# Rework of the modulation prologue: fp32 staging and on-engine casts of the adaLN weights, a batched head normalisation, and a four-matrix first conv chunk

A Trainium2 kernel in raw Bass for eight cores, reviewed for correctness before it was run.

## The reference

~~~python
import jax, jax.numpy as jnp
from jax import lax
import numpy as np
D_MODEL = 1024
BATCH = 32
SEQ = 2048
DEPTH = 1
CHUNK = 64
EXPAND = 2
E_TOTAL = EXPAND * D_MODEL
E_POOL = E_TOTAL // 2
E_CONV = E_TOTAL // 2
POOL_WINDOWS = (2, 4, 8, 16)
N_POOL_GROUPS = len(POOL_WINDOWS)
POOL_GROUP = E_POOL // N_POOL_GROUPS
CONV_K = 3
N_BRANCHES = 2
RMS_EPS = 1e-6
IN_SPLITS = (E_POOL, E_POOL,
             E_CONV, E_CONV, E_CONV, E_CONV,
             D_MODEL, D_MODEL)
IN_WIDTH = sum(IN_SPLITS)
kernel_name = "hybrid_pool_shortconv_gated_merge_adaln"
def rmsnorm(x, g):
    xf = x.astype(jnp.float32)
    r = lax.rsqrt(jnp.mean(xf * xf, axis=-1, keepdims=True) + RMS_EPS)
    return (xf * r).astype(x.dtype) * g
def split_cols(z):
    idx = np.cumsum(IN_SPLITS)[:-1].tolist()
    return jnp.split(z, idx, axis=-1)
def multiscale_pool_residual(u, pool_w):
    b, s, _ = u.shape
    uf = u.astype(jnp.float32)
    cs = jnp.pad(jnp.cumsum(uf, axis=1), ((0, 0), (1, 0), (0, 0)))
    pos = jnp.arange(1, s + 1, dtype=jnp.float32)
    groups = []
    for gi, w in enumerate(POOL_WINDOWS):
        sl = slice(gi * POOL_GROUP, (gi + 1) * POOL_GROUP)
        c_g = cs[:, :, sl]
        lagged = jnp.pad(c_g, ((0, 0), (w, 0), (0, 0)))[:, : s + 1]
        wsum = c_g[:, 1:] - lagged[:, 1:]
        cnt = jnp.minimum(pos, float(w))[None, :, None]
        groups.append(wsum / cnt - uf[:, :, sl])
    pooled = jnp.stack(groups, axis=2)
    mixed = jnp.einsum("bsgi,gio->bsgo", pooled, pool_w.astype(jnp.float32))
    return mixed.reshape(b, s, E_POOL).astype(u.dtype)
def causal_depthwise_conv(v, k, bias):
    s = v.shape[1]
    vp = jnp.pad(v, ((0, 0), (CONV_K - 1, 0), (0, 0)))
    out = bias
    for j in range(CONV_K):
        out = out + vp[:, j:j + s] * k[j]
    return out
def setup_inputs(seed: int = 0) -> dict:
    key = jax.random.key(seed)
    ks = jax.random.split(key, 16)
    f32 = jnp.float32
    nrm = lambda k, shape, sc: jax.random.normal(k, shape, f32) * sc
    return {
        "x": nrm(ks[0], (BATCH, SEQ, D_MODEL), 1.0),
        "c": nrm(ks[1], (BATCH, D_MODEL), 1.0),
        "ada_w": nrm(ks[2], (DEPTH, D_MODEL, 3 * D_MODEL), 0.2 * D_MODEL ** -0.5),
        "ada_b": nrm(ks[3], (DEPTH, 3 * D_MODEL), 0.02),
        "norm_g": 1.0 + nrm(ks[4], (DEPTH, D_MODEL), 0.05),
        "w_in": nrm(ks[5], (DEPTH, D_MODEL, IN_WIDTH), D_MODEL ** -0.5),
        "b_in": nrm(ks[6], (DEPTH, IN_WIDTH), 0.02),
        "pool_w": nrm(ks[7], (DEPTH, N_POOL_GROUPS, POOL_GROUP, POOL_GROUP), POOL_GROUP ** -0.5),
        "pool_scale": 1.0 + nrm(ks[8], (DEPTH, E_POOL), 0.1),
        "conv_w": nrm(ks[9], (DEPTH, CONV_K, E_CONV), CONV_K ** -0.5),
        "conv_b": nrm(ks[10], (DEPTH, E_CONV), 0.02),
        "w_out_a": nrm(ks[11], (DEPTH, E_POOL, D_MODEL), E_POOL ** -0.5),
        "w_out_b": nrm(ks[12], (DEPTH, E_CONV, D_MODEL), E_CONV ** -0.5),
        "w_o": nrm(ks[13], (DEPTH, D_MODEL, D_MODEL), D_MODEL ** -0.5),
        "final_g": 1.0 + nrm(ks[14], (D_MODEL,), 0.05),
    }
def reference(x, c, ada_w, ada_b, norm_g, w_in, b_in, pool_w, pool_scale,
              conv_w, conv_b, w_out_a, w_out_b, w_o, final_g):
    c_act = jax.nn.silu(c)
    for l in range(DEPTH):
        mod = c_act @ ada_w[l] + ada_b[l]
        shift, scale, gate = jnp.split(mod, 3, axis=-1)
        h = rmsnorm(x, norm_g[l]) * (1.0 + scale[:, None, :]) + shift[:, None, :]
        z = h @ w_in[l] + b_in[l]
        a_v, a_g, b_B, b_C, b_v, b_g, m_a, m_b = split_cols(z)
        y_a = multiscale_pool_residual(a_v, pool_w[l]) * pool_scale[l] * jax.nn.silu(a_g)
        o_a = y_a @ w_out_a[l]
        y_b = b_B * causal_depthwise_conv(b_C * b_v, conv_w[l], conv_b[l]) * jax.nn.silu(b_g)
        o_b = y_b @ w_out_b[l]
        merged = jax.nn.sigmoid(m_a) * o_a + jax.nn.sigmoid(m_b) * o_b
        x = x + gate[:, None, :] * (merged @ w_o[l])
    return rmsnorm(x, final_g)
~~~

## The kernel before

This version passed the check below.

Parts that the change does not touch are left out, as marked.

~~~python
import numpy as np
from contextlib import ExitStack
import concourse.bass as bass
import concourse.mybir as mybir
from concourse.bass_utils import run_bass_kernel_spmd
F32 = mybir.dt.float32
BF16 = mybir.dt.bfloat16
I32 = mybir.dt.int32
AF = mybir.ActivationFunctionType
ALU = mybir.AluOpType
D = 1024
SEQ = 2048
NCORES = 8
TP = 1024
NWS = 72
NSLOT = 8
EPS = 1e-6
WINDOWS = (2, 4, 8, 16)
class Buf:
    __slots__ = ("name", "w", "r")
    def __init__(self, name):
        self.name = name
        self.w = None
        self.r = {}
class Prog:
    ENGS = ("pe", "act", "dve", "pool", "sp")
    def __init__(self, nc, stack):
# ... lines 28 to 33 left out
        for e in ("pe", "act", "dve", "pool"):
            self.esem[e] = stack.enter_context(nc.semaphore("s_" + e))
# ... lines 36 to 68 left out
    def op(self, eng, fn, reads=(), writes=()):
        waits = self._waits(eng, reads, writes)
        self.cnt[eng] += 1
        tok = (("e", eng), self.cnt[eng])
        self.q[eng].append((fn, waits, ("e", eng), 1))
        self._mark(tok, reads, writes)
        return tok
    def dma(self, eng, semname, fn, reads=(), writes=()):
        if semname not in self.dsem:
            self.dsem[semname] = self.stack.enter_context(self.nc.semaphore("d_" + semname))
# ... lines 79 to 82 left out
        if prev > 0 and self.known[eng].get(s, 0) < prev:
            self.known[eng][s] = prev
            waits.append((s, prev))
        self.dcnt[semname] += 16
        tok = (s, self.dcnt[semname])
        self.q[eng].append((fn, waits, s, 16))
        self._mark(tok, reads, writes)
        return tok
    def final_wait(self, eng):
        waits = [(("d", n), v) for n, v in self.dcnt.items() if v > 0]
        self.q[eng].append((None, waits, None, 0))
    def _sem(self, s):
        kind, name = s
        return self.esem[name] if kind == "e" else self.dsem[name]
    def emit(self):
        nc = self.nc
        with nc.Block() as block:
            def run(engname):
                def body(e):
                    for fn, waits, s, inc in self.q[engname]:
                        for (ws, wv) in waits:
                            e.wait_ge(self._sem(ws), wv)
                        if fn is None:
                            continue
                        ins = fn(e)
                        ins.then_inc(self._sem(s), inc)
                return body
            block.tensor(run("pe"))
            block.scalar(run("act"))
            block.vector(run("dve"))
            block.gpsimd(run("pool"))
            block.sync(run("sp"))
def build_nc(nseq):
    NT = nseq * SEQ
    NPASS = NT // TP
    nc = bass.Bass("TRN2", target_bir_lowering=False)
    dt_in = lambda n, sh: nc.dram_tensor(n, sh, F32, kind="ExternalInput").ap()
    x_d = dt_in("x", [NT, D])
    xt_d = dt_in("xT", [8, 128, NT])
    cT_d = dt_in("cT", [128, 8 * nseq])
    ws_d = dt_in("ws", [NWS, 128, 1024])
    wvt_d = dt_in("wvt", [128, 8192])
    adaw_d = dt_in("adaw", [8, 128, 2048])
    adag_d = dt_in("adag", [128, 8192])
    wo_d = dt_in("wo", [128, 8192])
    pw_d = dt_in("pw", [128, 2048])
    cv_d = dt_in("cvec", [128, 136])
    bc_d = dt_in("bcv", [2, 1024])
    y_d = nc.dram_tensor("y", [NT, D], F32, kind="ExternalOutput").ap()
    wb_d = nc.dram_tensor("wb", [NWS + 8, 128, 1024], BF16, kind="Internal").ap()
    rs_d = nc.dram_tensor("rs", [NPASS, 1024], F32, kind="Internal").ap()
    gd_d = nc.dram_tensor("gd", [nseq, 1024], BF16, kind="Internal").ap()
    with ExitStack() as st:
        P = Prog(nc, st)
        sbt = lambda n, sh, dt: st.enter_context(nc.sbuf_tensor("sb_" + n, sh, dt))
        pst = lambda n, sh, dt: st.enter_context(nc.psum_tensor("ps_" + n, sh, dt))
        bufs = lambda n, k: [Buf("%s%d" % (n, i)) for i in range(k)]
        hT = [sbt("hT%d" % i, [128, 8, TP], BF16) for i in range(2)]
        ya = sbt("ya", [128, 8, TP], BF16)
        yb = sbt("yb", [128, 8, TP], BF16)
        mg = sbt("mg", [128, 8, TP], BF16)
        wsl = [sbt("wsl%d" % i, [128, 8, 128], BF16) for i in range(NSLOT)]
        wo = sbt("wo", [128, 8, 1024], BF16)
        gbc = sbt("gbc", [128, 1024], BF16)
        fgbc = sbt("fgbc", [128, 1024], F32)
        cvec = sbt("cvec", [128, 136], F32)
        ident = sbt("ident", [128, 128], BF16)
        cT = sbt("cT", [128, 8 * nseq], F32)
        scb = sbt("scb", [128, 8, nseq], BF16)
        mod = sbt("mod", [128, 8, nseq], F32)
# ... lines 153 to 159 left out
        XT = [sbt("xt%d" % i, [128, 1024], F32) for i in range(2)]
        XF = [sbt("xf%d" % i, [128, 1024], F32) for i in range(2)]
        rb = sbt("rb", [128, 1024], F32)
        XNB = [rb[:, i * 512:(i + 1) * 512].bitcast(BF16) for i in range(2)]
        junk = sbt("junk", [128, 1024], BF16)
        NXN = 4
        XN = [sbt("xn%d" % i, [128, 1024], F32) for i in range(NXN)]
        stat = sbt("stat", [128, 3, 8], F32)
        nwt = sbt("nwt", [128, 32], F32)
        T1 = [sbt("t1_%d" % i, [128, TP], F32) for i in range(2)]
        T2 = [sbt("t2_%d" % i, [128, TP], F32) for i in range(2)]
        T3 = [sbt("t3_%d" % i, [128, TP], F32) for i in range(2)]
        V = [sbt("v_%d" % i, [128, TP + 2], F32) for i in range(2)]
        U = [sbt("u_%d" % i, [128, TP + 16], F32) for i in range(2)]
        SA = sbt("sa", [128, TP + 16], F32)
        SB = sbt("sb", [128, TP + 16], F32)
# ... lines 176 to 179 left out
        NZ = 4
        Z = [pst("z%d" % i, [128, 1024], F32) for i in range(NZ)]
        bZ = bufs("z", NZ)
        bhT = [bufs("hT0_", 8), bufs("hT1_", 8)]
        braw = bufs("raw", 8)
        bya = bufs("ya", 8)
        byb = bufs("yb", 8)
        bmg = bufs("mg", 8)
        bws = bufs("ws", NSLOT)
        bwb = bufs("wb", NWS + 8)
        bwv = bufs("wv", 8)
        brs = bufs("rs", NPASS)
        bgd = Buf("gd")
        bada = bufs("ada", 8)
        badz = bufs("adz", 2)
        bwvt = bufs("wvt", 4)
        badg = bufs("adg", 4)
        bconst = Buf("const")
        bident = Buf("ident")
        bcT = Buf("cT")
        bscb = Buf("scb")
        bab1 = Buf("ab1")
        bfg = Buf("fg")
        bcv = Buf("cvec")
        bbf = Buf("bfold")
        bbv = Buf("bvb")
        bwo = bufs("wo", 8)
        bmod = bufs("mod", 8)
        bgbc = Buf("gbc")
        bXT = bufs("xt", 2)
        bXF = bufs("xf", 2)
        brb = Buf("rb")
        bXNB = bufs("xnb", 2)
        bjunk = Buf("junk")
        bXN = bufs("xn", NXN)
        bst = bufs("stat", 3)
        bnwp = bufs("nwp", 2)
        bnwt = bufs("nwt", 2)
        bT1 = bufs("t1_", 2)
        bT2 = bufs("t2_", 2)
# ... lines 220 to 235 left out
        def steps(p):
            conv = [("conv", j) for j in range(8)]
            pool = [("pool", i) for i in range(8)]
            if p == 0:
                out = conv[0:3] + [("fold", 0)]
                for i in range(8):
                    out.append(pool[i])
                    out += conv[i + 3:i + 4]
                return out
            return [s for i in range(8) for s in (pool[i], conv[i])]
        def weights_of(step):
            kind, i = step
            if kind == "conv":
                return [("z", 24 + i), ("z", 32 + i), ("z", 40 + i), ("z", 16 + i)]
            if kind == "pool":
                return [("f", i), ("f", i + 1)] if i % 2 == 0 else [("z", 7 + i), ("z", 8 + i)]
            return []
        def weights_in(p):
            out = [w for s in steps(p) for w in weights_of(s)]
            for j in range(8):
                out += [("a", j), ("z", 48 + j), ("b", j), ("z", 56 + j)]
            return out
        order = [w for w in weights_in(0) if w[0] != "f"]
        place = {w: n for n, w in enumerate(order)}
        for c in range(8):
            place[("f", c)] = NWS + c
        stream = [(p, w) for p in range(NPASS) for w in weights_in(p) if p > 0 or w[0] != "f"]
        first = len(order)
        extras = []
        def issue_w(n):
            if n >= len(stream):
                return
            slot = n % NSLOT
            at = place[stream[n][1]]
            dst = wsl[slot]
            if n < first:
                P.dma("pool", "w%d" % slot,
                      lambda e: e.dma_start(out=dst[:].rearrange("p k n -> p (k n)"), in_=ws_d[at]),
                      writes=[bws[slot]])
            else:
                P.dma("sp", "v%d" % slot,
                      lambda e: e.dma_start(out=dst[:].rearrange("p k n -> p (k n)"), in_=wb_d[at]),
                      reads=[bwb[at]], writes=[bws[slot]])
            if extras:
                extras.pop(0)()
        def keep_w(n):
            if n >= first:
                return
            slot = n % NSLOT
            at = place[stream[n][1]]
            P.dma("sp", "k%d" % slot,
                  lambda e: e.dma_start(out=wb_d[at], in_=wsl[slot][:].rearrange("p k n -> p (k n)")),
                  reads=[bws[slot]], writes=[bwb[at]])
        later = []
        def after(steps_on, fn):
            later.append([steps_on, fn])
        def tick():
            due = [f for f in later if f[0] <= 1]
            rest = [f for f in later if f[0] > 1]
            later[:] = rest
            for f in rest:
                f[0] -= 1
            for f in due:
                f[1]()
        stage = [(XT[0], bXT[0]), (XT[1], bXT[1]), (T1[0], bT1[0]), (T1[1], bT1[1]),
                 (T2[0], bT2[0]), (T2[1], bT2[1]), (T3[0], bT3[0]), (T3[1], bT3[1])]
        adat = [(ya if m < 4 else yb)[:].rearrange("p k n -> p (k n)")[:, (m % 4) * 2048:(m % 4 + 1) * 2048]
                .rearrange("p (k s n) -> p k s n", k=8, s=2) for m in range(8)]
        zrot = {"n": 0}
        wpos = {"n": 0}
        tcnt = {"n": 0}
        def next_z():
            i = zrot["n"] % NZ
            zrot["n"] += 1
            return i
        def next_t():
            ti = tcnt["n"] % 2
            tcnt["n"] += 1
            return ti
        def take_w(p, expect):
            n = wpos["n"]
            assert stream[n] == (p, expect), (stream[n], p, expect)
            keep_w(n)
            wpos["n"] += 1
            return n
        def mm_chunk(e, zb, w, src):
            ins = None
            for k in range(8):
                for sblk in range(2):
                    ins = e.matmul(Z[zb][:, sblk * 512:(sblk + 1) * 512], w[:, k, :],
                                   src[:, k, sblk * 512:(sblk + 1) * 512], start=(k == 0), stop=(k == 7))
            return ins
        def z_mm(p, zc):
            own = p == 0 and zc < 8
            zb = next_z()
            hb = p % 2
            if own:
                w = hT[1][:, zc, :].rearrange("p (k n) -> p k n", k=8)
                P.op("pe", lambda e: mm_chunk(e, zb, w, hT[hb]), reads=[bwv[zc]] + bhT[hb], writes=[bZ[zb]])
                return zb
            n = take_w(p, ("f" if zc < 8 else "z", zc))
            slot = n % NSLOT
            P.op("pe", lambda e: mm_chunk(e, zb, wsl[slot], hT[hb]), reads=[bws[slot]] + bhT[hb], writes=[bZ[zb]])
            issue_w(n + NSLOT)
            return zb
        def o_mm(p, kind, j, ysb, bysb):
            n = take_w(p, (kind, j))
            slot = n % NSLOT
            zb = next_z()
            P.op("pe", lambda e: mm_chunk(e, zb, wsl[slot], ysb), reads=[bws[slot]] + bysb, writes=[bZ[zb]])
            issue_w(n + NSLOT)
            return zb
        def rstd(ss, out, breads, bout):
            P.op("dve", lambda e: e.tensor_scalar(out=ss, in0=ss, scalar1=1.0 / D, scalar2=EPS,
                                                  op0=ALU.mult, op1=ALU.add), reads=breads, writes=breads)
            k = ss.shape[1]
            P.op("pool", lambda e: e.tensor_tensor(out=out, in0=ss, in1=mhalf[:, 0:k], op=ALU.pow),
                 reads=breads + [bconst], writes=[bout])
        def load_ada(m):
            P.dma("pool", "ada%d" % m,
                  lambda e: e.dma_start(out=adat[m].rearrange("p k s n -> p (k s n)"), in_=adaw_d[m]),
                  writes=[bada[m]])
        def head():
            P.dma("act", "s0", lambda e: e.dma_start(out=cvec[:], in_=cv_d), writes=[bcv])
            P.dma("act", "s1", lambda e: e.dma_start(out=cT[:], in_=cT_d), writes=[bcT])
            for t in range(8):
                buf, bb = stage[t]
                P.dma("sp", "xs%d" % t,
                      lambda e, buf=buf, t=t: e.dma_start(out=buf[:], in_=x_d[t * 128:(t + 1) * 128, :]),
                      writes=[bb])
            P.op("pool", lambda e: e.memset(mhalf[:], -0.5), writes=[bconst])
            P.op("pool", lambda e: e.memset(ident[:], 0.0), writes=[bident])
            P.op("pool", lambda e: e.affine_select(out=ident[:], in_=ident[:], pattern=[[-1, 128]],
                                                   compare_op=ALU.not_equal, fill=1.0, base=0, channel_multiplier=1),
                 reads=[bident], writes=[bident])
            P.op("pool", lambda e: e.iota(invi[:], pattern=[[1, 16]], base=1, channel_multiplier=0),
                 writes=[btfix])
            load_ada(0)
            for n in range(3):
                issue_w(n)
            P.op("act", lambda e: e.activation(out=scb[:].rearrange("p k b -> p (k b)"), in_=cT[:], func=AF.Silu),
                 reads=[bcT], writes=[bscb])
            P.op("dve", lambda e: e.tensor_copy(out=invc[:], in_=invi[:]), reads=[btfix], writes=[bconst])
            P.op("dve", lambda e: e.reciprocal(out=invc[:], in_=invc[:]), reads=[bconst], writes=[bconst])
            P.op("dve", lambda e: e.tensor_scalar(out=ab1[:], in0=cvec[:, 8:16], scalar1=1.0, scalar2=None,
                                                  op0=ALU.add), reads=[bcv], writes=[bab1])
            P.op("dve", lambda e: e.tensor_copy(out=bvb[:], in_=cvec[:, 32:40]), reads=[bcv], writes=[bbv])
            def front(t):
                buf, bb = stage[t]
                s = t % 2
                P.op("act", lambda e: e.activation(out=junk[:], in_=buf[:], func=AF.Square,
                                                   accum_out=nwt[:, 8 * s:8 * s + 1]),
                     reads=[bb], writes=[bjunk, bnwp[s]])
                rstd(nwt[:, 8 * s:8 * s + 1], nwt[:, 8 * s + 1:8 * s + 2], [bnwp[s]], bnwt[s])
            def back(t):
                buf, bb = stage[t]
                s = t % 2
                xnb = XNB[s]
                P.op("dve", lambda e: e.tensor_scalar(out=xnb, in0=buf[:], scalar1=nwt[:, 8 * s + 1:8 * s + 2],
                                                      scalar2=None, op0=ALU.mult),
                     reads=[bb, bnwt[s]], writes=[bXNB[s]])
                zb = next_z()
                PT = Z[zb][:, 0:512].bitcast(BF16).rearrange("p (f t) -> p f t", t=128)
                def tr(e):
                    ins = None
                    for fc in range(8):
                        ins = e.transpose(PT[:, fc, :], xnb[:, fc * 128:(fc + 1) * 128], ident[:])
                    return ins
                P.op("pe", tr, reads=[bXNB[s], bident], writes=[bZ[zb]])
                dst = hT[0][:, :, t * 128:(t + 1) * 128]
                if s == 0:
                    P.op("dve", lambda e: e.tensor_copy(out=dst, in_=PT), reads=[bZ[zb]], writes=[braw[t]])
                else:
                    P.op("act", lambda e: e.activation(out=dst, in_=PT, func=AF.Copy),
                         reads=[bZ[zb]], writes=[braw[t]])
            front(0)
            for t in range(8):
                if t + 1 < 8:
                    front(t + 1)
                if t == 3:
                    for m in range(1, 8):
                        load_ada(m)
                    for n in range(3, NSLOT):
                        issue_w(n)
                back(t)
        def head_z():
            ns = [take_w(0, w) for w in (("z", 24), ("z", 32), ("z", 40))]
            zbs = [next_z() for _ in ns]
            za = next_z()
            def ada(m):
                q = m % 2
                ps = Z[za][:, q * 512:q * 512 + 2 * nseq].rearrange("p (s b) -> p s b", s=2)
                def mm(e):
                    ins = None
                    for s in range(2):
                        for k in range(8):
                            ins = e.matmul(ps[:, s, :], adat[m][:, k, s, :], scb[:, k, :],
                                           start=(k == 0), stop=(k == 7))
                    return ins
                P.op("pe", mm, reads=[bada[m], bscb], writes=[badz[q]] + ([bZ[za]] if m < 2 else []))
                P.op("dve", lambda e: e.tensor_scalar(out=mod[:, m, :], in0=ps[:, 0, :], scalar1=cvec[:, m:m + 1],
                                                      scalar2=None, op0=ALU.add),
                     reads=[badz[q], bZ[za], bcv], writes=[bmod[m]])
                P.op("dve", lambda e: e.tensor_scalar(out=Asc[:, m, :], in0=ps[:, 1, :], scalar1=ab1[:, m:m + 1],
                                                      scalar2=cvec[:, 24 + m:25 + m], op0=ALU.add, op1=ALU.mult),
                     reads=[badz[q], bZ[za], bcv, bab1], writes=[bmod[m]])
                P.op("dve", lambda e: e.tensor_scalar(out=hT[0][:, m, :], in0=hT[0][:, m, :],
                                                      scalar1=Asc[:, m, 0:1], scalar2=mod[:, m, 0:1],
                                                      op0=ALU.mult, op1=ALU.add),
                     reads=[bmod[m]] + braw, writes=[bhT[0][m]])
            def zk(m):
                def mm(e):
                    ins = None
                    for n, zb in zip(ns, zbs):
                        for sblk in range(2):
                            ins = e.matmul(Z[zb][:, sblk * 512:(sblk + 1) * 512], wsl[n % NSLOT][:, m, :],
                                           hT[0][:, m, sblk * 512:(sblk + 1) * 512], start=(m == 0), stop=(m == 7))
                    return ins
                P.op("pe", mm, reads=[bws[n % NSLOT] for n in ns] + [bhT[0][m]], writes=[bZ[z] for z in zbs])
            ada(0)
            for m in range(8):
                if m + 1 < 8:
                    ada(m + 1)
                zk(m)
            extras.append(lambda: P.dma(
                "pool", "spw", lambda e: e.dma_start(out=pw.rearrange("p g k n -> p (g k n)"), in_=pw_d),
                writes=[bSA]))
            for g in range(4):
                extras.append(lambda g=g: P.dma(
                    "pool", "swv%d" % g,
                    lambda e: e.dma_start(out=mg[:, 2 * g:2 * g + 2, :].rearrange("p k n -> p (k n)"),
                                          in_=wvt_d[:, g * 2048:(g + 1) * 2048]), writes=[bwvt[g]]))
            for n in ns:
                issue_w(n + NSLOT)
            return zbs
        def fold():
            for g in range(4):
                for h in range(2):
                    zb = next_z()
                    def mm(e, g=g, h=h, zb=zb):
                        ins = None
                        for kl in range(4):
                            kt = h * 4 + kl
                            for ih in range(2):
                                ins = e.matmul(Z[zb][:, kl * 256:(kl + 1) * 256],
                                               mg[:, g * 2 + ih, kt * 128:(kt + 1) * 128], pw[:, g, ih, :],
                                               start=(ih == 0), stop=(ih == 1))
                        return ins
                    P.op("pe", mm, reads=[bSA, bwvt[g]], writes=[bZ[zb]])
                    src = Z[zb][:].rearrange("p (k o n) -> p o k n", k=4, o=2)
                    dst = hT[1][:, 2 * g:2 * g + 2, h * 512:(h + 1) * 512].rearrange("p o (k n) -> p o k n", k=4)
                    wr = [bwv[2 * g], bwv[2 * g + 1]]
                    if h == 0:
                        P.op("act", lambda e, src=src, dst=dst: e.activation(out=dst, in_=src, func=AF.Copy),
                             reads=[bZ[zb]], writes=wr)
                    else:
                        P.op("dve", lambda e, src=src, dst=dst: e.tensor_copy(out=dst, in_=src),
                             reads=[bZ[zb]], writes=wr)
            zb = next_z()
# ... lines 495 to 507 left out
            for q in range(4):
                extras.append(lambda q=q: P.dma(
                    "pool", "sag%d" % q,
                    lambda e: e.dma_start(out=mg[:, 2 * q:2 * q + 2, :].rearrange("p k n -> p (k n)"),
                                          in_=adag_d[:, q * 2048:(q + 1) * 2048]), writes=[badg[q], bwvt[q]]))
        def gate():
            zb = next_z()
            row = XF[0]
            res = XF[1][:, 0:512].bitcast(BF16)
            def mm(e):
                ins = None
                for h in range(2):
                    for k in range(8):
                        ins = e.matmul(Z[zb][0:nseq, h * 512:(h + 1) * 512], scb[:, k, :],
                                       mg[:, k, h * 512:(h + 1) * 512], start=(k == 0), stop=(k == 7))
                return ins
            P.op("pe", mm, reads=badg + [bscb], writes=[bZ[zb]] + bmg)
            P.op("dve", lambda e: e.tensor_tensor(out=res[0:nseq, :], in0=Z[zb][0:nseq, :], in1=row[0:nseq, :],
                                                  op=ALU.add),
                 reads=[bZ[zb], bXF[0]], writes=[bXF[1]])
            P.dma("sp", "gd", lambda e: e.dma_start(out=gd_d, in_=res[0:nseq, :]), reads=[bXF[1]], writes=[bgd])
            load_wo(0)
        def load_wo(b):
            P.dma("sp", "gb", lambda e: e.dma_start(out=gbc[:], in_=gd_d[b:b + 1, :].to_broadcast([128, 1024])),
                  reads=[bgd], writes=[bgbc])
            def dma_k(k):
                P.dma("pool", "swo%d" % k,
                      lambda e: e.dma_start(out=wo[:, k, :], in_=wo_d[:, k * 1024:(k + 1) * 1024]),
                      writes=[bwo[k]])
            def scale_k(k):
                P.op("dve", lambda e: e.tensor_tensor(out=wo[:, k, :], in0=wo[:, k, :], in1=gbc[:], op=ALU.mult),
                     reads=[bwo[k], bgbc], writes=[bwo[k]])
            for k in range(8):
                wo_work.append(lambda k=k: dma_k(k))
            for k in range(8):
                wo_work.append(lambda k=k: scale_k(k))
        wo_work = []
        def drain_wo(n):
# ... lines 546 to 548 left out
        def load_x(p, t):
            s = t % 2
            src = x_d[p * TP:(p + 1) * TP, :].rearrange("(q t) d -> t q d", t=8)[t]
            P.dma("sp", "xt%d" % s, lambda e: e.dma_start(out=XT[s][:], in_=src), writes=[bXT[s]])
        def prep_front(p, t):
            s = t % 2
            q = p % 2
            P.op("act", lambda e: e.activation(out=junk[:], in_=XT[s][:], func=AF.Square,
                                               accum_out=stat[:, q, t:t + 1]),
                 reads=[bXT[s]], writes=[bjunk, bst[q]])
        def prep_r(p):
            q = p % 2
            rstd(stat[:, q, :], stat[:, 2, :], [bst[q]], bst[2])
        def prep_rb(p):
            P.dma("sp", "rs", lambda e: e.dma_start(out=rs_d[p].rearrange("(q t) -> q t", t=8), in_=stat[:, 2, :]),
# ... lines 564 to 580 left out
        def conv_chunk(p, j, hooks=(), pre=None):
# ... lines 582 to 588 left out
            zC = pre[0] if pre else z_mm(p, 24 + j)
            P.op("act", lambda e: e.activation(out=t1[:], in_=Z[zC][:], func=AF.Identity, bias=c_bin(24 + j), scale=1.0),
                 reads=[bZ[zC], bcv], writes=[bT1[ti]])
            for f in hooks[0:1]:
                f()
            zv = pre[1] if pre else z_mm(p, 32 + j)
            P.op("dve", lambda e: e.scalar_tensor_tensor(out=v[:, 2:TP + 2], in0=Z[zv][:], scalar=c_bin(32 + j),
                                                         in1=t1[:], op0=ALU.add, op1=ALU.mult),
                 reads=[bZ[zv], bT1[ti], bcv], writes=[bV[ti]])
            if half == 0:
                P.op("dve", lambda e: e.tensor_copy(out=Vh[:, j, :], in_=v[:, TP:TP + 2]), reads=[bV[ti]],
                     writes=[bVh[j]])
            zg = pre[2] if pre else z_mm(p, 40 + j)
            P.op("act", lambda e: e.activation(out=t2[:], in_=Z[zg][:], func=AF.Silu, bias=c_bin(40 + j), scale=1.0),
                 reads=[bZ[zg], bcv], writes=[bT2[ti]])
            for f in hooks[1:2]:
                f()
            P.op("act", lambda e: e.activation(out=t3[:], in_=v[:, 2:TP + 2], func=AF.Identity, scale=c_cw(j, 2),
                                               bias=c_cb(j)),
                 reads=[bV[ti], bcv], writes=[bT3[ti]])
            P.op("dve", lambda e: e.scalar_tensor_tensor(out=t3[:], in0=v[:, 1:TP + 1], scalar=c_cw(j, 1), in1=t3[:],
                                                         op0=ALU.mult, op1=ALU.add),
                 reads=[bV[ti], bT3[ti], bcv], writes=[bT3[ti]])
            P.op("dve", lambda e: e.scalar_tensor_tensor(out=t3[:], in0=v[:, 0:TP], scalar=c_cw(j, 0), in1=t3[:],
                                                         op0=ALU.mult, op1=ALU.add),
                 reads=[bV[ti], bT3[ti], bcv], writes=[bT3[ti]])
            zB = z_mm(p, 16 + j)
            P.op("dve", lambda e: e.scalar_tensor_tensor(out=t3[:], in0=Z[zB][:], scalar=c_bin(16 + j), in1=t3[:],
                                                         op0=ALU.add, op1=ALU.mult),
                 reads=[bZ[zB], bT3[ti], bcv], writes=[bT3[ti]])
            P.op("dve", lambda e: e.tensor_tensor(out=yb[:, j, :], in0=t3[:], in1=t2[:], op=ALU.mult),
                 reads=[bT3[ti], bT2[ti]], writes=[byb[j]])
        def pool_A(p, g):
            half = p % 2
            for ci in range(2):
                c = 2 * g + ci
                u = U[ci]
                if half == 0:
                    P.op("dve", lambda e, u=u: e.memset(u[:, 0:16], 0.0), writes=[bU[ci]])
                else:
                    P.op("dve", lambda e, u=u, c=c: e.tensor_copy(out=u[:, 0:16], in_=Uh[:, c, :]), reads=[bUh[c]],
                         writes=[bU[ci]])
                zb = z_mm(p, c)
                P.op("act", lambda e, u=u, zb=zb, c=c: e.activation(out=u[:, 16:TP + 16], in_=Z[zb][:],
                                                                   func=AF.Identity, bias=bfold[:, c:c + 1], scale=1.0),
                     reads=[bZ[zb], bbf], writes=[bU[ci]])
                if half == 0:
# ... lines 636 to 706 left out
        def tail_mm(p, t):
            buf, bb, _ = tile_of(p, t)
            zb = next_z()
            def mm(e, ks):
                ins = None
                for dh in range(2):
# ... lines 713 to 723 left out
        def tail_fa(p, t):
# ... lines 725 to 727 left out
            P.op("act", lambda e: e.activation(out=junk[:], in_=buf[:], func=AF.Square, accum_out=ssc),
                 reads=[bb], writes=[bjunk, bnwp[q]])
            rstd(ssc, nwt[:, 17 + 8 * q:18 + 8 * q], [bnwp[q]], bnwt[q])
        def tail_fb(p, t):
            buf, bb, _ = tile_of(p, t)
            q = t % 2
            y = nwt[:, 17 + 8 * q:18 + 8 * q]
            P.op("dve", lambda e: e.scalar_tensor_tensor(out=buf[:], in0=buf[:], scalar=y, in1=fgbc[:],
                                                         op0=ALU.mult, op1=ALU.mult),
                 reads=[bb, bnwt[q], bfg], writes=[bb])
        def tail_step(p, i):
            if 0 <= i < 8:
# ... lines 740 to 743 left out
            if 0 <= t < 8:
                tail_fb(p, t)
                if p == NPASS - 1:
                    tail_store(p, t)
                else:
                    after(1, lambda: tail_store(p, t))
                    if t + NXN < 8:
                        after(2, lambda: tail_xload(p, t + NXN))
        def seq_of(p):
            return (p * TP) // SEQ
        head()
        pre = head_z()
        for p in range(NPASS):
            nxt = p + 1 < NPASS
            seq = steps(p)
            pending = []
            si = 0
            n_step = -1
            while si < len(seq):
                kind, i = seq[si]
                si += 1
# ... lines 765 to 767 left out
                if kind == "conv":
                    conv_chunk(p, i, pre=pre)
                    pre = None
                    continue
                n_step += 1
# ... lines 773 to 834 left out
        for i in range(10):
            tail_step(NPASS - 1, i)
        P.final_wait("sp")
        P.emit()
    assert len(order) == NWS
    return nc, order
def _chunk_layout(w, c):
    blk = w[:, c * 128:(c + 1) * 128].reshape(8, 128, 128)
    return np.ascontiguousarray(blk.transpose(1, 0, 2)).reshape(128, 1024)
def _host_layout(inputs, nseq, ncores, order):
    f = lambda a: np.ascontiguousarray(np.asarray(a, dtype=np.float32))
    x = f(inputs["x"]); c = f(inputs["c"])
    ada_w = f(inputs["ada_w"])[0]; ada_b = f(inputs["ada_b"])[0]; norm_g = f(inputs["norm_g"])[0]
    w_in = f(inputs["w_in"])[0]; b_in = f(inputs["b_in"])[0]; pool_w = f(inputs["pool_w"])[0]
    pool_scale = f(inputs["pool_scale"])[0]; conv_w = f(inputs["conv_w"])[0]; conv_b = f(inputs["conv_b"])[0]
    w_out_a = f(inputs["w_out_a"])[0]; w_out_b = f(inputs["w_out_b"])[0]; w_o = f(inputs["w_o"])[0]
    final_g = f(inputs["final_g"])
    ws = np.empty((NWS, 128, 1024), np.float32)
    for n, (kind, idx) in enumerate(order):
        src = {"z": w_in, "a": w_out_a, "b": w_out_b}[kind]
        ws[n] = _chunk_layout(src, idx)
    adaw = np.ascontiguousarray(ada_w[:, 0:2048].reshape(8, 128, 2, 8, 128).transpose(3, 1, 0, 2, 4))
    adaw = adaw.reshape(8, 128, 2048)
    adag = np.ascontiguousarray(ada_w[:, 2048:3072].reshape(8, 128, 1024).transpose(1, 0, 2)).reshape(128, 8192)
    wvt = np.ascontiguousarray(w_in[:, 0:1024].T.reshape(8, 128, 1024).transpose(1, 0, 2)).reshape(128, 8192)
    wo = np.ascontiguousarray(w_o.reshape(8, 128, 1024).transpose(1, 0, 2)).reshape(128, 8192)
    pw = np.ascontiguousarray(pool_w.reshape(4, 2, 128, 256).transpose(2, 0, 1, 3)).reshape(128, 2048)
    cvec = np.empty((128, 136), np.float32)
    cvec[:, 0:24] = ada_b.reshape(24, 128).T
    cvec[:, 24:32] = norm_g.reshape(8, 128).T
    cvec[:, 32:96] = b_in.reshape(64, 128).T
    cvec[:, 96:104] = pool_scale.reshape(8, 128).T
    cvec[:, 104:128] = conv_w.reshape(3, 8, 128).transpose(2, 1, 0).reshape(128, 24)
    cvec[:, 128:136] = conv_b.reshape(8, 128).T
    bcv = np.stack([ada_b[2048:3072], final_g]).astype(np.float32)
    in_maps = []
    for i in range(ncores):
        xs = x[i * nseq:(i + 1) * nseq].reshape(nseq * SEQ, D)
        cs = c[i * nseq:(i + 1) * nseq]
        cT = np.ascontiguousarray(cs.reshape(nseq, 8, 128).transpose(2, 1, 0)).reshape(128, 8 * nseq)
        xT = np.ascontiguousarray(xs.T).reshape(8, 128, nseq * SEQ)
        in_maps.append({"x": np.ascontiguousarray(xs), "xT": xT, "cT": cT, "ws": ws, "wvt": wvt, "adaw": adaw,
                        "adag": adag, "wo": wo, "pw": pw,
                        "cvec": cvec, "bcv": bcv})
    return in_maps
_NC_CACHE = {}
def kernel(**inputs):
    B = np.asarray(inputs["x"]).shape[0]
# ... lines 883 to 891 left out
~~~

## The change

The adaLN shift and scale weights used to arrive through casting DMAs on the pool queue. They now come as sixteen plain fp32 loads on the sync queue into memory that is idle at that point (`mg`, `wo`, `hT[1]`, `XN`), and ScalarE and VectorE each cast one half per chunk to bf16 into `ya`/`yb`. The head's squares, rstd and transposes are split so that the engines run ahead of each other. The first conv chunk also precomputes its fourth projection, sharing one PSUM tensor with the modulation matmuls.

~~~diff
--- before.py
+++ after.py
@@ -121,9 +121,9 @@
     xt_d = dt_in("xT", [8, 128, NT])
     cT_d = dt_in("cT", [128, 8 * nseq])
     ws_d = dt_in("ws", [NWS, 128, 1024])
     wvt_d = dt_in("wvt", [128, 8192])
-    adaw_d = dt_in("adaw", [8, 128, 2048])
+    adaw_d = dt_in("adaw", [8, 2, 128, 1024])
     adag_d = dt_in("adag", [128, 8192])
     wo_d = dt_in("wo", [128, 8192])
     pw_d = dt_in("pw", [128, 2048])
     cv_d = dt_in("cvec", [128, 136])
@@ -189,10 +189,14 @@
         bwb = bufs("wb", NWS + 8)
         bwv = bufs("wv", 8)
         brs = bufs("rs", NPASS)
         bgd = Buf("gd")
-        bada = bufs("ada", 8)
-        badz = bufs("adz", 2)
+        bada = bufs("ada", 16)
+        badz = Buf("adz")
+        bhalf = Buf("zhalf")
+        bstg = bufs("stg", 12)
+        bss = bufs("ss", 8)
+        brr = bufs("rr", 8)
         bwvt = bufs("wvt", 4)
         badg = bufs("adg", 4)
         bconst = Buf("const")
         bident = Buf("ident")
@@ -261,18 +265,18 @@
             place[("f", c)] = NWS + c
         stream = [(p, w) for p in range(NPASS) for w in weights_in(p) if p > 0 or w[0] != "f"]
         first = len(order)
         extras = []
-        def issue_w(n):
+        def issue_w(n, behind=()):
             if n >= len(stream):
                 return
             slot = n % NSLOT
             at = place[stream[n][1]]
             dst = wsl[slot]
             if n < first:
                 P.dma("pool", "w%d" % slot,
                       lambda e: e.dma_start(out=dst[:].rearrange("p k n -> p (k n)"), in_=ws_d[at]),
-                      writes=[bws[slot]])
+                      reads=list(behind), writes=[bws[slot]])
             else:
                 P.dma("sp", "v%d" % slot,
                       lambda e: e.dma_start(out=dst[:].rearrange("p k n -> p (k n)"), in_=wb_d[at]),
                       reads=[bwb[at]], writes=[bws[slot]])
@@ -299,9 +303,12 @@
                 f[1]()
         stage = [(XT[0], bXT[0]), (XT[1], bXT[1]), (T1[0], bT1[0]), (T1[1], bT1[1]),
                  (T2[0], bT2[0]), (T2[1], bT2[1]), (T3[0], bT3[0]), (T3[1], bT3[1])]
         adat = [(ya if m < 4 else yb)[:].rearrange("p k n -> p (k n)")[:, (m % 4) * 2048:(m % 4 + 1) * 2048]
-                .rearrange("p (k s n) -> p k s n", k=8, s=2) for m in range(8)]
+                .rearrange("p (s k n) -> p s k n", s=2, k=8) for m in range(8)]
+        half16 = lambda t, i: t[:, 2 * i:2 * i + 2, :].bitcast(F32).rearrange("p k n -> p (k n)")
+        astage = [(half16(mg, i), bstg[i]) for i in range(4)] + [(half16(wo, i), bstg[4 + i]) for i in range(4)]
+        astage += [(half16(hT[1], i), bstg[8 + i]) for i in range(4)] + [(XN[i][:], bXN[i]) for i in range(4)]
         zrot = {"n": 0}
         wpos = {"n": 0}
         tcnt = {"n": 0}
         def next_z():
@@ -350,12 +357,8 @@
                                                   op0=ALU.mult, op1=ALU.add), reads=breads, writes=breads)
             k = ss.shape[1]
             P.op("pool", lambda e: e.tensor_tensor(out=out, in0=ss, in1=mhalf[:, 0:k], op=ALU.pow),
                  reads=breads + [bconst], writes=[bout])
-        def load_ada(m):
-            P.dma("pool", "ada%d" % m,
-                  lambda e: e.dma_start(out=adat[m].rearrange("p k s n -> p (k s n)"), in_=adaw_d[m]),
-                  writes=[bada[m]])
         def head():
             P.dma("act", "s0", lambda e: e.dma_start(out=cvec[:], in_=cv_d), writes=[bcv])
             P.dma("act", "s1", lambda e: e.dma_start(out=cT[:], in_=cT_d), writes=[bcT])
             for t in range(8):
@@ -369,90 +372,114 @@
                                                    compare_op=ALU.not_equal, fill=1.0, base=0, channel_multiplier=1),
                  reads=[bident], writes=[bident])
             P.op("pool", lambda e: e.iota(invi[:], pattern=[[1, 16]], base=1, channel_multiplier=0),
                  writes=[btfix])
-            load_ada(0)
-            for n in range(3):
+            for n in range(4):
                 issue_w(n)
-            P.op("act", lambda e: e.activation(out=scb[:].rearrange("p k b -> p (k b)"), in_=cT[:], func=AF.Silu),
-                 reads=[bcT], writes=[bscb])
+            for h in range(16):
+                P.dma("sp", "ah%d" % h,
+                      lambda e, h=h: e.dma_start(out=astage[h][0], in_=adaw_d[h // 2][h % 2]), writes=[astage[h][1]])
             P.op("dve", lambda e: e.tensor_copy(out=invc[:], in_=invi[:]), reads=[btfix], writes=[bconst])
             P.op("dve", lambda e: e.reciprocal(out=invc[:], in_=invc[:]), reads=[bconst], writes=[bconst])
             P.op("dve", lambda e: e.tensor_scalar(out=ab1[:], in0=cvec[:, 8:16], scalar1=1.0, scalar2=None,
                                                   op0=ALU.add), reads=[bcv], writes=[bab1])
             P.op("dve", lambda e: e.tensor_copy(out=bvb[:], in_=cvec[:, 32:40]), reads=[bcv], writes=[bbv])
-            def front(t):
+            def square(t):
                 buf, bb = stage[t]
-                s = t % 2
-                P.op("act", lambda e: e.activation(out=junk[:], in_=buf[:], func=AF.Square,
-                                                   accum_out=nwt[:, 8 * s:8 * s + 1]),
-                     reads=[bb], writes=[bjunk, bnwp[s]])
-                rstd(nwt[:, 8 * s:8 * s + 1], nwt[:, 8 * s + 1:8 * s + 2], [bnwp[s]], bnwt[s])
-            def back(t):
+                P.op("act", lambda e: e.activation(out=junk[:], in_=buf[:], func=AF.Square, accum_out=stat[:, 0, t:t + 1]),
+                     reads=[bb], writes=[bjunk, bss[t]])
+            def rms(t):
+                rstd(stat[:, 0, t:t + 1], stat[:, 1, t:t + 1], [bss[t]], brr[t])
+            def norm(t):
                 buf, bb = stage[t]
-                s = t % 2
-                xnb = XNB[s]
-                P.op("dve", lambda e: e.tensor_scalar(out=xnb, in0=buf[:], scalar1=nwt[:, 8 * s + 1:8 * s + 2],
+                xnb = XNB[t % 2]
+                P.op("dve", lambda e: e.tensor_scalar(out=xnb, in0=buf[:], scalar1=stat[:, 1, t:t + 1],
                                                       scalar2=None, op0=ALU.mult),
-                     reads=[bb, bnwt[s]], writes=[bXNB[s]])
+                     reads=[bb, brr[t], bss[t], bst[0], bst[1]], writes=[bXNB[t % 2]])
+            def turn(t):
+                xnb = XNB[t % 2]
                 zb = next_z()
                 PT = Z[zb][:, 0:512].bitcast(BF16).rearrange("p (f t) -> p f t", t=128)
                 def tr(e):
                     ins = None
                     for fc in range(8):
                         ins = e.transpose(PT[:, fc, :], xnb[:, fc * 128:(fc + 1) * 128], ident[:])
                     return ins
-                P.op("pe", tr, reads=[bXNB[s], bident], writes=[bZ[zb]])
-                dst = hT[0][:, :, t * 128:(t + 1) * 128]
-                if s == 0:
-                    P.op("dve", lambda e: e.tensor_copy(out=dst, in_=PT), reads=[bZ[zb]], writes=[braw[t]])
-                else:
-                    P.op("act", lambda e: e.activation(out=dst, in_=PT, func=AF.Copy),
-                         reads=[bZ[zb]], writes=[braw[t]])
-            front(0)
+                P.op("pe", tr, reads=[bXNB[t % 2], bident], writes=[bZ[zb]])
+                return zb, PT
+            def evac(t, zb, PT):
+                P.op("dve", lambda e: e.tensor_copy(out=hT[0][:, :, t * 128:(t + 1) * 128], in_=PT),
+                     reads=[bZ[zb]], writes=[braw[t]])
+            for t in range(8):
+                square(t)
+                if t == 4:
+                    P.op("act", lambda e: e.activation(out=scb[:].rearrange("p k b -> p (k b)"), in_=cT[:], func=AF.Silu),
+                         reads=[bcT], writes=[bscb])
+            turned = []
+            rms(0)
             for t in range(8):
                 if t + 1 < 8:
-                    front(t + 1)
-                if t == 3:
-                    for m in range(1, 8):
-                        load_ada(m)
-                    for n in range(3, NSLOT):
-                        issue_w(n)
-                back(t)
+                    rms(t + 1)
+                norm(t)
+                turned.append(turn(t))
+                if t > 0:
+                    evac(t - 1, *turned[t - 1])
+            evac(7, *turned[7])
+        def cast_ada(m):
+            for s in (1, 0):
+                src, bsrc = astage[2 * m + s]
+                dst = adat[m][:, s, :, :].rearrange("p k n -> p (k n)")
+                if s == 1:
+                    P.op("act", lambda e: e.activation(out=dst, in_=src, func=AF.Copy), reads=[bsrc],
+                         writes=[bada[2 * m + s]])
+                else:
+                    P.op("dve", lambda e, src=src, dst=dst: e.tensor_copy(out=dst, in_=src), reads=[bsrc],
+                         writes=[bada[2 * m + s]])
         def head_z():
-            ns = [take_w(0, w) for w in (("z", 24), ("z", 32), ("z", 40))]
+            ns = [take_w(0, w) for w in (("z", 24), ("z", 32), ("z", 40), ("z", 16))]
             zbs = [next_z() for _ in ns]
-            za = next_z()
+            za = zbs[3]
             def ada(m):
-                q = m % 2
-                ps = Z[za][:, q * 512:q * 512 + 2 * nseq].rearrange("p (s b) -> p s b", s=2)
+                cast_ada(m)
+                ps = Z[za][:, 512:512 + 2 * nseq].rearrange("p (s b) -> p s b", s=2)
                 def mm(e):
                     ins = None
                     for s in range(2):
                         for k in range(8):
-                            ins = e.matmul(ps[:, s, :], adat[m][:, k, s, :], scb[:, k, :],
+                            ins = e.matmul(ps[:, s, :], adat[m][:, s, k, :], scb[:, k, :],
                                            start=(k == 0), stop=(k == 7))
                     return ins
-                P.op("pe", mm, reads=[bada[m], bscb], writes=[badz[q]] + ([bZ[za]] if m < 2 else []))
+                P.op("pe", mm, reads=[bada[2 * m], bada[2 * m + 1], bscb], writes=[badz] + ([bZ[za]] if m == 0 else []))
                 P.op("dve", lambda e: e.tensor_scalar(out=mod[:, m, :], in0=ps[:, 0, :], scalar1=cvec[:, m:m + 1],
                                                       scalar2=None, op0=ALU.add),
-                     reads=[badz[q], bZ[za], bcv], writes=[bmod[m]])
+                     reads=[badz, bcv], writes=[bmod[m]])
                 P.op("dve", lambda e: e.tensor_scalar(out=Asc[:, m, :], in0=ps[:, 1, :], scalar1=ab1[:, m:m + 1],
                                                       scalar2=cvec[:, 24 + m:25 + m], op0=ALU.add, op1=ALU.mult),
-                     reads=[badz[q], bZ[za], bcv, bab1], writes=[bmod[m]])
+                     reads=[badz, bcv, bab1], writes=[bmod[m]])
                 P.op("dve", lambda e: e.tensor_scalar(out=hT[0][:, m, :], in0=hT[0][:, m, :],
                                                       scalar1=Asc[:, m, 0:1], scalar2=mod[:, m, 0:1],
                                                       op0=ALU.mult, op1=ALU.add),
                      reads=[bmod[m]] + braw, writes=[bhT[0][m]])
-            def zk(m):
+            def part(e, m, c, sblk):
+                return e.matmul(Z[zbs[c]][:, sblk * 512:(sblk + 1) * 512], wsl[ns[c] % NSLOT][:, m, :],
+                                hT[0][:, m, sblk * 512:(sblk + 1) * 512], start=(m == 0), stop=(m == 7))
+            def run(pairs):
                 def mm(e):
                     ins = None
-                    for n, zb in zip(ns, zbs):
-                        for sblk in range(2):
-                            ins = e.matmul(Z[zb][:, sblk * 512:(sblk + 1) * 512], wsl[n % NSLOT][:, m, :],
-                                           hT[0][:, m, sblk * 512:(sblk + 1) * 512], start=(m == 0), stop=(m == 7))
+                    for m, c, sblk in pairs:
+                        ins = part(e, m, c, sblk)
                     return ins
-                P.op("pe", mm, reads=[bws[n % NSLOT] for n in ns] + [bhT[0][m]], writes=[bZ[z] for z in zbs])
+                return mm
+            bw4 = [bws[n % NSLOT] for n in ns]
+            def zk(m):
+                if m < 7:
+                    P.op("pe", run([(m, c, s) for c in range(4) for s in range(2) if (c, s) != (3, 1)]),
+                         reads=bw4 + [bhT[0][m]], writes=[bZ[zb] for zb in zbs[0:3]] + [bhalf])
+                    return
+                for c in range(3):
+                    P.op("pe", run([(7, c, 0), (7, c, 1)]), reads=[bw4[c], bhT[0][7]], writes=[bZ[zbs[c]]])
+                P.op("pe", run([(7, 3, 0)]), reads=[bw4[3], bhT[0][7]], writes=[bhalf])
+                P.op("pe", run([(k, 3, 1) for k in range(8)]), reads=[bw4[3]] + bhT[0], writes=[badz, bhalf, bZ[za]])
             ada(0)
             for m in range(8):
                 if m + 1 < 8:
                     ada(m + 1)
@@ -463,9 +490,9 @@
             for g in range(4):
                 extras.append(lambda g=g: P.dma(
                     "pool", "swv%d" % g,
                     lambda e: e.dma_start(out=mg[:, 2 * g:2 * g + 2, :].rearrange("p k n -> p (k n)"),
-                                          in_=wvt_d[:, g * 2048:(g + 1) * 2048]), writes=[bwvt[g]]))
+                                          in_=wvt_d[:, g * 2048:(g + 1) * 2048]), writes=[bwvt[g], bstg[g]]))
             for n in ns:
                 issue_w(n + NSLOT)
             return zbs
         def fold():
@@ -532,9 +559,9 @@
                   reads=[bgd], writes=[bgbc])
             def dma_k(k):
                 P.dma("pool", "swo%d" % k,
                       lambda e: e.dma_start(out=wo[:, k, :], in_=wo_d[:, k * 1024:(k + 1) * 1024]),
-                      writes=[bwo[k]])
+                      writes=[bwo[k], bstg[4 + k // 2]])
             def scale_k(k):
                 P.op("dve", lambda e: e.tensor_tensor(out=wo[:, k, :], in0=wo[:, k, :], in1=gbc[:], op=ALU.mult),
                      reads=[bwo[k], bgbc], writes=[bwo[k]])
             for k in range(8):
@@ -611,9 +638,9 @@
                  reads=[bV[ti], bT3[ti], bcv], writes=[bT3[ti]])
             P.op("dve", lambda e: e.scalar_tensor_tensor(out=t3[:], in0=v[:, 0:TP], scalar=c_cw(j, 0), in1=t3[:],
                                                          op0=ALU.mult, op1=ALU.add),
                  reads=[bV[ti], bT3[ti], bcv], writes=[bT3[ti]])
-            zB = z_mm(p, 16 + j)
+            zB = pre[3] if pre else z_mm(p, 16 + j)
             P.op("dve", lambda e: e.scalar_tensor_tensor(out=t3[:], in0=Z[zB][:], scalar=c_bin(16 + j), in1=t3[:],
                                                          op0=ALU.add, op1=ALU.mult),
                  reads=[bZ[zB], bT3[ti], bcv], writes=[bT3[ti]])
             P.op("dve", lambda e: e.tensor_tensor(out=yb[:, j, :], in0=t3[:], in1=t2[:], op=ALU.mult),
@@ -751,8 +778,11 @@
                         after(2, lambda: tail_xload(p, t + NXN))
         def seq_of(p):
             return (p * TP) // SEQ
         head()
+        issue_w(4)
+        for n in range(5, NSLOT):
+            issue_w(n, behind=[astage[2 * n - 1][1]])
         pre = head_z()
         for p in range(NPASS):
             nxt = p + 1 < NPASS
             seq = steps(p)
@@ -852,10 +882,10 @@
     ws = np.empty((NWS, 128, 1024), np.float32)
     for n, (kind, idx) in enumerate(order):
         src = {"z": w_in, "a": w_out_a, "b": w_out_b}[kind]
         ws[n] = _chunk_layout(src, idx)
-    adaw = np.ascontiguousarray(ada_w[:, 0:2048].reshape(8, 128, 2, 8, 128).transpose(3, 1, 0, 2, 4))
-    adaw = adaw.reshape(8, 128, 2048)
+    adaw = np.ascontiguousarray(ada_w[:, 0:2048].reshape(8, 128, 2, 8, 128).transpose(3, 2, 1, 0, 4))
+    adaw = adaw.reshape(8, 2, 128, 1024)
     adag = np.ascontiguousarray(ada_w[:, 2048:3072].reshape(8, 128, 1024).transpose(1, 0, 2)).reshape(128, 8192)
     wvt = np.ascontiguousarray(w_in[:, 0:1024].T.reshape(8, 128, 1024).transpose(1, 0, 2)).reshape(128, 8192)
     wo = np.ascontiguousarray(w_o.reshape(8, 128, 1024).transpose(1, 0, 2)).reshape(128, 8192)
     pw = np.ascontiguousarray(pool_w.reshape(4, 2, 128, 256).transpose(2, 0, 1, 3)).reshape(128, 2048)
~~~

## The check

The check is the build for the chip, then a run in the instruction-level simulator with its race detector on. The run must end, and the outputs must be finite and agree with the reference within bounds. The ways it can end:

A. it passes
B. a data race: two accesses to the same memory (SBUF, PSUM or DRAM) that nothing orders, a PSUM bank conflict among them
C. a semaphore race: a wait that different increments can meet, or an increment or clear that is not ordered with a wait and can change what the wait sees
D. deadlock or hang: instructions wait on each other for ever, whether the build finds the cycle, the simulator stops, or the run times out
E. NaN or inf turns up in an output or on the way
F. wrong values: finite, but they differ from the reference by more than the check allows
G. a read of memory that was never written or still holds another tile's data, or an access out of bounds
H. the build refuses the kernel: no space, an operand or instruction that the hardware rules do not allow, or a check of the builder such as low-precision accumulation
I. the chip stops the program with an error

## The review, before the run

**Least trusted: `cast_ada`.** `P.op` only queues the function, and `emit` calls it much later with `ins = fn(e)`. A lambda therefore sees its free variables as they stand after the enclosing function has returned.

In `for s in (1, 0)` the VectorE branch binds its operands with `lambda e, src=src, dst=dst`. The ScalarE branch is `lambda e: e.activation(out=dst, in_=src, func=AF.Copy)` with no defaults. The loop ends on s=0, so at emission the ScalarE lambda holds the s=0 pair.

For m=0, ScalarE is recorded as reading `astage[1]` and writing `bada[1]`. It actually reads `astage[0]` and writes `adat[0][:, 0]`. This has three consequences, repeated for all eight m:

- ScalarE waits on `d_ah1`, but it reads the bytes that DMA `ah0` writes. Nothing makes ScalarE wait on `d_ah0`. The Trainium skill's DMA page says that two DMAs on one queue are not ordered in completion.
- ScalarE and VectorE both write `adat[m][:, 0]`. Their recorded buffers are `bada[2m+1]` and `bada[2m]`, so no wait is made between them. ScalarE's earlier work is squares and the Silu, and none of it orders the two casts.
- `adat[m][:, 1]` is never written. The PE reads it in `ada(m)` with s=1. The scale product would be NaN and would spread through `Asc` into `hT[0]`.

The PE waits on both casts, so the unordered accesses occur before the PE reads the unwritten half. With the race detector on, the race should be the first report.

**Staging memory reuse, by recorded buffer.**
- `mg`: `swv` now writes `bstg[g]`, matching slots 0–3. Safe.
- `wo`: `dma_k` writes `bstg[4 + k // 2]`, matching two k rows per slot. Safe.
- `XN`: the slots use `bXN` directly. Safe, provided the omitted loads also mark `bXN`.
- `hT[1]`: `fold` does not name `bstg[8..11]`. Its copies wait for fold matmuls, which follow the PE waits on the casts and on `bhT[0][7]`. Safe transitively.
- `ya`/`yb`: conv 0 writes `yb` after waiting for the PE's last run on `pre[3]`, which is later than every ada matmul. Safe.

**PSUM.** After eight turns `zbs` is Z0–Z3, and ada uses the second bank of Z3. `ada(0)` writes `bZ[za]`, so it waits for `evac(7)`. Each later ada writes `badz` and waits for VectorE's two reads. The partial sums in Z3's first bank are in a separate bank, so `start` clears nothing of theirs. The deferred `run([(k, 3, 1) for k in range(8)])` writes `badz` and `bZ[za]`, so it follows the last modulation read. Conv 0 then sees the right token.

**Weight stream.** Four `take_w` calls follow `weights_of(("conv", 0))`: 24, 32, 40, 16. Four refills of `n + NSLOT` follow. Slots 0–3 are issued in `head` and 4–7 after it. `behind` names `astage[9]`, `[11]` and `[13]`, all already issued on SP with no waits, so there is no cycle.

**Head.** `square`, `rms` and `norm` use per-column `bss`/`brr`. `norm` also reads `bst[0]` and `bst[1]`, which protects `stat` from later passes. XNB alternates and waits for the transpose two steps back. `evac(t-1)` frees Z in time for four-deep rotation.

**Layout.** The host transpose (3,2,1,0,4) gives (m, s, p, k, n), matching `adaw_d[h // 2][h % 2]` and `"p (s k n) -> p s k n"`. Each `half16` view is 2×1024 bf16, which is 1024 fp32. The sizes agree.

Chances: A 2%, B 70%, C 1%, D 1%, E 10%, F 3%, G 11%, H 1%, I 1%.

Forecast: B

## The result

The version read memory that it had not written, or went out of bounds.

~~~text
RuntimeError: Attempt to read data for sbuf tensor sb_ya (id: 8) accessed memory that's uninitialized
~~~

## The repair

A later version passed the same check. Against the failing version:

~~~diff
--- before.py
+++ after.py
@@ -423,19 +423,19 @@
                 turned.append(turn(t))
                 if t > 0:
                     evac(t - 1, *turned[t - 1])
             evac(7, *turned[7])
         def cast_ada(m):
             for s in (1, 0):
                 src, bsrc = astage[2 * m + s]
                 dst = adat[m][:, s, :, :].rearrange("p k n -> p (k n)")
                 if s == 1:
-                    P.op("act", lambda e: e.activation(out=dst, in_=src, func=AF.Copy), reads=[bsrc],
+                    P.op("act", lambda e, src=src, dst=dst: e.activation(out=dst, in_=src, func=AF.Copy), reads=[bsrc],
                          writes=[bada[2 * m + s]])
                 else:
                     P.op("dve", lambda e, src=src, dst=dst: e.tensor_copy(out=dst, in_=src), reads=[bsrc],
                          writes=[bada[2 * m + s]])
         def head_z():
             ns = [take_w(0, w) for w in (("z", 24), ("z", 32), ("z", 40), ("z", 16))]
             zbs = [next_z() for _ in ns]
             za = zbs[3]
             def ada(m):
~~~

## Why

`P.op` does not call the function it is given. It appends `(fn, waits, ("e", eng), 1)` to a queue, and `emit` runs `ins = fn(e)` after all the Python that builds the kernel has finished. A free variable of such a lambda therefore has the value it held when its enclosing function returned.

In `cast_ada` the loop `for s in (1, 0)` assigns `src` and `dst` twice in one function scope. The VectorE lambda fixes its pair with `src=src, dst=dst`. The ScalarE lambda, `lambda e: e.activation(out=dst, in_=src, func=AF.Copy)`, fixes nothing. It is queued on the s=1 trip but runs with the values of the last trip, s=0. Each call of `cast_ada` has its own scope, so for every m both engines copy `astage[2m]` into `adat[m][:, 0]`. Nothing shown writes `adat[m][:, 1]` before the PE reads it.

The bookkeeping does not show this. `reads=[bsrc]` and `writes=[bada[2 * m + s]]` are evaluated at queue time with s=1. So `bada[1]` counts as written, and the PE's `reads=[bada[2 * m], bada[2 * m + 1], bscb]` turns into waits on casts that did run. The waits are met, but one of the two halves is empty.

`adat[0]` is the first 2048 columns of the flattened `ya`, viewed as `"p (s k n) -> p s k n"`. Half s=0 is columns 0 to 1023 and half s=1 is columns 1024 to 2047. `ada(0)` is the first modulation step. Its matmul loop runs s=0 for eight k values over written columns. The ninth matmul (s=1, k=0) reads columns 1024 to 1151, which the code shown leaves unwritten at that point. That gives `sb_ya` and "uninitialized" in the message. The message names the tensor but no chunk or instruction; the chunk and the matmul are read from the code.

The repair changes one line, giving the ScalarE lambda `src=src, dst=dst`. Each cast then uses the pair it was queued with, both halves of every chunk are filled, and the recorded buffers match the real accesses. This is a cure and does not merely silence the check. No other line of the repair differs. The rest of the change, such as the shared `za` bank, `badz`, `bhalf`, `bstg` and the `behind` argument, stands unaltered in the version that passed.

The wrong binding also had a second effect. ScalarE read the bytes of DMA `ah0` while waiting only for `ah1`, and it wrote the same bytes of `ya` as VectorE with no recorded order between the two. The same line removes this too. The run stopped at the unwritten read, so the evidence does not settle whether the race detector would have reported these accesses, or when it reports at all.

## On a chip

Yes, by the code: the PE would multiply by whatever bytes lay in the s=1 halves of `ya` and `yb`, so `Asc`, `hT[0]` and everything computed from them would be wrong, with no error to be expected from the code. This was not run on a chip.

## The review in hindsight

The review named the cause: the ScalarE lambda in `cast_ada` without defaults, and from it that "`adat[m][:, 1]` is never written" and that the PE reads it. It chose another letter, B, and gave G 11%.

The step that went wrong is "With the race detector on, the race should be the first report." It assumed that the detector stops the run at the moment of the unordered accesses, which nothing shown states. It also predicted that the unwritten half would be read as NaN and spread, where the simulator refused the read.

The code did not say which consequence would be reported first. The PE's read of the s=1 half meets unwritten bytes on every schedule, because no instruction shown writes those bytes before `ada(0)` reads them. The missing order also follows from the recorded buffers, but putting the race first needed the detector's reporting rule as well. A certain unwritten read should have carried more weight than 11%.

## What to carry to other kernels

Where a builder queues lambdas and calls them later, check that each lambda made inside a Python loop binds every variable the loop reassigns, and compare sibling branches: one with defaults beside one without is a warning. Buffer records evaluated at queue time can look right while the instruction touches other memory, so check that the access patterns cover every byte that is read. When one mistake has several consequences, separate those that happen on every schedule from those that depend on timing or on when a checker reports.
